# A change to a kernel

A Trainium2 kernel in Tile for eight cores. Each change is traced through the code before it is run; then its result is given, and at the end why.

## The reference

~~~python
import jax, jax.numpy as jnp
from jax import lax
import numpy as np
D_MODEL = 1024
BATCH = 1
SEQ = 1024
DEPTH = 1
MIX_WIDTH = D_MODEL
ATT_WIDTH = MIX_WIDTH // 2
GMLP_WIDTH = MIX_WIDTH - ATT_WIDTH
ATT_HEAD_DIM = 64
N_ATT_HEADS = ATT_WIDTH // ATT_HEAD_DIM
N_GMLP_GROUPS = 8
GMLP_GROUP_DIM = GMLP_WIDTH // N_GMLP_GROUPS
CHUNK = 128
Q_BLOCK = 128
D_FF = 2816
CONV_WIDTH = 3
EPS = 1e-6
Q_END = ATT_WIDTH
K_END = 2 * ATT_WIDTH
V_END = 3 * ATT_WIDTH
U_END = V_END + GMLP_WIDTH
G_END = U_END + GMLP_WIDTH
IN_COLS = G_END + N_ATT_HEADS
kernel_name = "fox_gmlp_convffn_hybrid"
def rmsnorm(x, gain):
    xf = x.astype(jnp.float32)
    y = xf * lax.rsqrt(jnp.mean(xf * xf, axis=-1, keepdims=True) + EPS)
    return y.astype(x.dtype) * gain
def forgetting_attention(q, k, v, log_f):
    B, S, H, Dh = q.shape
    nb = S // Q_BLOCK
    c = jnp.cumsum(log_f, axis=1)
    c_k = c.transpose(0, 2, 1)[:, :, None, :]
    key_pos = jnp.arange(S)
    qb = q.reshape(B, nb, Q_BLOCK, H, Dh).transpose(1, 0, 2, 3, 4)
    cb = c.reshape(B, nb, Q_BLOCK, H).transpose(1, 0, 3, 2)
    pb = key_pos.reshape(nb, Q_BLOCK)
    scale = Dh ** -0.5
    def block(args):
        qi, ci, pi = args
        logits = jnp.einsum('bqhd,bkhd->bhqk', qi, k).astype(jnp.float32) * scale
        logits = logits + ci[..., None] - c_k
        causal = pi[:, None] >= key_pos[None, :]
        logits = jnp.where(causal, logits, -jnp.inf)
        p = jax.nn.softmax(logits, axis=-1).astype(v.dtype)
        return jnp.einsum('bhqk,bkhd->bqhd', p, v)
    out = lax.map(block, (qb, cb, pb))
    return out.transpose(1, 0, 2, 3, 4).reshape(B, S, H * Dh)
def chunked_spatial_gating(u, vg, v_gain, w_s, b_s):
    B, S, G, Dg = u.shape
    nc = S // CHUNK
    vg = rmsnorm(vg, v_gain.reshape(G, Dg))
    vc = vg.reshape(B, nc, CHUNK, G, Dg)
    w = w_s * jnp.tril(jnp.ones((CHUNK, CHUNK), dtype=w_s.dtype))
    mixed = jnp.einsum('gij,bnjgd->bnigd', w, vc) + b_s.T[None, None, :, :, None]
    return (u * mixed.reshape(B, S, G, Dg)).reshape(B, S, G * Dg)
def conv_ffn(x, w_up, conv_w, conv_b, w_down):
    h = x @ w_up
    h = lax.conv_general_dilated(
        h, conv_w[:, None, :], window_strides=(1,),
        padding=[(CONV_WIDTH - 1, 0)],
        dimension_numbers=('NWC', 'WIO', 'NWC'),
        feature_group_count=h.shape[-1]) + conv_b
    a, g = jnp.split(h, 2, axis=-1)
    return (jax.nn.silu(g) * a) @ w_down
def setup_float32(seed: int = 0) -> dict:
    key = jax.random.key(0)
    ks = jax.random.split(key, 16)
    f32 = jnp.float32
    x = jax.random.normal(ks[0], (BATCH, SEQ, D_MODEL), f32)
    norm_mix_g = 1.0 + 0.02 * jax.random.normal(ks[1], (DEPTH, D_MODEL), f32)
    w_in = jax.random.normal(ks[2], (DEPTH, D_MODEL, IN_COLS), f32) * D_MODEL ** -0.5
    b_forget = 2.0 + 0.5 * jax.random.normal(ks[3], (DEPTH, N_ATT_HEADS), f32)
    gmlp_norm_g = 1.0 + 0.02 * jax.random.normal(ks[4], (DEPTH, GMLP_WIDTH), f32)
    w_spatial = jax.random.normal(ks[5], (DEPTH, N_GMLP_GROUPS, CHUNK, CHUNK), f32) * CHUNK ** -0.5
    b_spatial = 1.0 + 0.1 * jax.random.normal(ks[6], (DEPTH, N_GMLP_GROUPS, CHUNK), f32)
    w_out = jax.random.normal(ks[7], (DEPTH, MIX_WIDTH, D_MODEL), f32) * MIX_WIDTH ** -0.5
    norm_ffn_g = 1.0 + 0.02 * jax.random.normal(ks[8], (DEPTH, D_MODEL), f32)
    w_up = jax.random.normal(ks[9], (DEPTH, D_MODEL, 2 * D_FF), f32) * D_MODEL ** -0.5
    conv_w = jax.random.normal(ks[10], (DEPTH, CONV_WIDTH, 2 * D_FF), f32) * CONV_WIDTH ** -0.5
    conv_b = 0.01 * jax.random.normal(ks[11], (DEPTH, 2 * D_FF), f32)
    w_down = jax.random.normal(ks[12], (DEPTH, D_FF, D_MODEL), f32) * D_FF ** -0.5
    norm_final_g = 1.0 + 0.02 * jax.random.normal(ks[13], (D_MODEL,), f32)
    return {"x": x, "norm_mix_g": norm_mix_g, "w_in": w_in, "b_forget": b_forget,
            "gmlp_norm_g": gmlp_norm_g, "w_spatial": w_spatial, "b_spatial": b_spatial,
            "w_out": w_out, "norm_ffn_g": norm_ffn_g, "w_up": w_up, "conv_w": conv_w,
            "conv_b": conv_b, "w_down": w_down, "norm_final_g": norm_final_g}
def reference_float32(x, norm_mix_g, w_in, b_forget, gmlp_norm_g, w_spatial, b_spatial,
              w_out, norm_ffn_g, w_up, conv_w, conv_b, w_down, norm_final_g):
    B, S, _ = x.shape
    h = x
    for layer in range(DEPTH):
        xn = rmsnorm(h, norm_mix_g[layer])
        proj = xn @ w_in[layer]
        q = proj[..., :Q_END].reshape(B, S, N_ATT_HEADS, ATT_HEAD_DIM)
        k = proj[..., Q_END:K_END].reshape(B, S, N_ATT_HEADS, ATT_HEAD_DIM)
        v = proj[..., K_END:V_END].reshape(B, S, N_ATT_HEADS, ATT_HEAD_DIM)
        log_f = jax.nn.log_sigmoid(
            (proj[..., G_END:] + b_forget[layer]).astype(jnp.float32))
        att = forgetting_attention(q, k, v, log_f)
        uv = jax.nn.gelu(proj[..., V_END:G_END])
        u = uv[..., :GMLP_WIDTH].reshape(B, S, N_GMLP_GROUPS, GMLP_GROUP_DIM)
        vg = uv[..., GMLP_WIDTH:].reshape(B, S, N_GMLP_GROUPS, GMLP_GROUP_DIM)
        sg = chunked_spatial_gating(u, vg, gmlp_norm_g[layer], w_spatial[layer], b_spatial[layer])
        mix = jnp.concatenate([att, sg], axis=-1)
        h = h + mix @ w_out[layer]
        h = h + conv_ffn(rmsnorm(h, norm_ffn_g[layer]), w_up[layer], conv_w[layer],
                         conv_b[layer], w_down[layer])
    return rmsnorm(h, norm_final_g)
_drawn_inputs = setup_float32
def setup_float32(seed=0):
    import zlib
    import numpy as np
    out = dict(_drawn_inputs(seed))
    spreads = {}
    factors = {'norm_mix_g': 3.543,
     'gmlp_norm_g': 8.0,
     'norm_ffn_g': 4.552,
     'conv_b': 22.153,
     'norm_final_g': 7.537}
    for name, (base, spread) in spreads.items():
        noise = np.random.default_rng([zlib.crc32(name.encode()), seed]).standard_normal(out[name].shape)
        drawn = base * np.exp(spread * noise) if base else spread * noise
        out[name] = __import__('jax').numpy.asarray(drawn.astype(out[name].dtype))
    for name, factor in factors.items():
        out[name] = (out[name] * factor).astype(out[name].dtype)
    return out
def setup_inputs():
    return {k: jnp.asarray(v).astype(jnp.bfloat16) for k, v in setup_float32(0).items()}
def reference(**inputs):
    out = reference_float32(**{k: v.astype(jnp.float32) for k, v in inputs.items()})
    return jax.tree.map(lambda v: v.astype(jnp.bfloat16), out)
~~~

## The kernel

This version passes the check below. Parts that the changes do not touch are left out, as marked.

~~~python
import concourse.bass as bass
from concourse import mybir
from concourse.libnrt import PhysicalAddress
from concourse.replica_groups import get_dma_mask_from_physical, logical_to_physical_core_id
from concourse.kernels.custom_comms.mesh import tile_mesh_allgather_device, tile_mesh_alltoall_device
AF = mybir.ActivationFunctionType
ALU = mybir.AluOpType
AX = mybir.AxisListType
BF = mybir.dt.bfloat16
F32 = mybir.dt.float32
G8 = [list(range(8))]
EPS = 1e-6
NEG = -1.0e30
def input_shard_spec():
    eight = ("core_a", "core_b", "hbm")
    return {
        "w_spatial": (None, eight, None, None),
        "b_spatial": (None, eight, None),
        "gmlp_norm_g": (None, eight),
        "b_forget": (None, eight),
    }
def kernel(tc, ins, outs):
    nc = tc.nc
    out = outs[0][0]
    x = ins["x"][0]
    w_in = ins["w_in"][0]
    w_out = ins["w_out"][0]
    w_up = ins["w_up"][0]
    w_down = ins["w_down"][0]
    E = mybir.EngineType
    with tc.sbuf_pool(name="sb", bufs=1) as sb, tc.sbuf_pool(name="wk", bufs=2) as wk, tc.psum_pool(
        name="pp", bufs=8
    ) as pp, tc.manual_schedule(engines={E.PE, E.Activation, E.DVE, E.SP}):
        TAGS = {"ps": 4, "nat": 3, "po": 1}
        def ps(dt=F32, shape=(128, 512), tag="ps"):
            return pp.tile(list(shape), dt, tag=tag, name=tag, bufs=TAGS[tag])
        identf = sb.tile([128, 128], F32, name="identf")
        ident = sb.tile([128, 128], BF, name="ident")
        triu = sb.tile([128, 128], F32, name="triu")
        onesf = sb.tile([128, 128], F32, name="onesf")
        onesb = sb.tile([1, 128], BF, name="onesb")
        maskq = sb.tile([128, 128], BF, name="maskq")
        pairs = sb.tile([128, 128], F32, name="pairs")
        quads = sb.tile([128, 128], F32, name="quads")
        epst = sb.tile([128, 1], F32, name="epst")
        mhalf = sb.tile([128, 64], F32, name="mhalf")
        zb = sb.tile([128, 512], BF, name="zb")
        w_in_sb = sb.tile([128, 8, 321], BF, name="w_in_sb", tag="early0")
        w_out_sb = sb.tile([128, 8, 1024], BF, name="w_out_sb")
        w_up_sb = sb.tile([128, 8, 768], BF, name="w_up_sb")
        w_dn_sb = [sb.tile([128, 3, 1024], BF, name=f"wd{r}") for r in range(6)] + [None, None]
        xt = sb.tile([128, 4, 1024], BF, name="xt", tag="early1")
        xrp = sb.tile([128, 512], BF, name="xrp")
        xr = [sb.tile([128, 512], BF, name=f"xr{h}") for h in range(2)]
        rows = sb.tile([17, 128], BF, name="rows")
        prow = sb.tile([1, 1024 + 65], BF, name="prow")
        cw = sb.tile([4, 768], BF, name="cw")
        wsp = sb.tile([128, 128], BF, name="wsp")
        gate = sb.tile([1, 8], BF, name="gate")
        gatef = sb.tile([1, 1], F32, name="gatef")
        nc.scalar.preload_act_table_set("natural_log_exp_and_others")
        nc.sync.dma_start(out=xt[:, 0, :], in_=x[0:128, :])
        nc.sync.dma_start(out=xt[:, 1, :], in_=x[128:256, :])
        nc.sync.dma_start(out=rows[0:8, :], in_=ins["norm_mix_g"][0].rearrange("(t p) -> t p", p=128))
        nc.sync.dma_start(out=xt[:, 2, :], in_=x[256:384, :])
        nc.sync.dma_start(out=rows[8:16, :], in_=ins["norm_ffn_g"][0].rearrange("(t p) -> t p", p=128))
        nc.sync.dma_start(out=rows[16:17, :], in_=ins["b_spatial"][0])
        nc.sync.dma_start(out=xt[:, 3, :], in_=x[384:512, :])
        pid = nc.sync.partition_id()
        ff0 = (pid * 384 - ((pid + 1) >> 3) * 256).with_bounds(min_val=0, max_val=2432)
        nc.vector.memset(zb[:], 0.0)
        nc.vector.memset(identf[:], 0.0)
        nc.gpsimd.memset(mhalf[:], -0.5)
        nc.vector.memset(onesf[:], 1.0)
        nc.vector.memset(onesb[:], 1.0)
        nc.vector.memset(epst[:], EPS)
        nc.gpsimd.affine_select(out=identf[:], in_=identf[:], compare_op=ALU.not_equal, fill=1.0, base=0,
                                pattern=[[-1, 128]], channel_multiplier=1)
        nc.vector.tensor_copy(ident[:], identf[:])
        nc.gpsimd.affine_select(out=maskq[:], in_=zb[:, 0:128], compare_op=ALU.is_ge, fill=NEG, base=0,
                                pattern=[[-1, 128]], channel_multiplier=1)
        nc.gpsimd.affine_select(out=triu[:], in_=onesf[:], compare_op=ALU.is_ge, fill=0.0, base=0,
                                pattern=[[1, 128]], channel_multiplier=-1)
        for m, n in ((pairs, 64), (quads, 32)):
            for a in range(0, 128, n):
                nc.gpsimd.tensor_copy(m[a:a + n, :].rearrange("p (b f) -> p b f", f=n),
                                      identf[a:a + n, a:a + n].unsqueeze(1).to_broadcast([n, 128 // n, n]))
        def load_xrp():
            for c in range(2):
                nc.sync.dma_start(out=xrp[c * 64:(c + 1) * 64, :],
                                  in_=x[bass.ds(pid * 64 + 512, 64), c * 512:(c + 1) * 512])
        def load_xr(h):
            v = x[bass.ds(pid * 64 + h * 512, 64), :].rearrange("(q p) (c n) -> c p q n", q=2, c=4)
            for c in range(4):
                nc.sync.dma_start(out=xr[h][c * 32:(c + 1) * 32, :].rearrange("p (q n) -> p q n", q=2), in_=v[c])
        w_in_v = w_in.rearrange("(t p) c -> p t c", p=128)
        def load_w_in():
            nc.sync.dma_start(out=w_in_sb[:, :, 320:321], in_=w_in_v[:, :, bass.ds(pid + 2560, 1)])
            for dst, src in ((128, 1536), (192, 2048), (256, 1024), (0, 0), (64, 512)):
                nc.sync.dma_start(out=w_in_sb[:, :, dst:dst + 64], in_=w_in_v[:, :, bass.ds(pid * 64 + src, 64)])
        nc.gpsimd.dma_start(out=prow[:, 0:64], in_=ins["gmlp_norm_g"][:, :])
        nc.gpsimd.dma_start(out=prow[:, 64:65], in_=ins["b_forget"][:, :])
        nc.gpsimd.dma_start(out=wsp[:], in_=ins["w_spatial"][0, 0])
        nc.gpsimd.dma_start(out=prow[:, 65:65 + 1024], in_=ins["norm_final_g"][:].unsqueeze(0))
        def load_cw():
            for a in range(2):
                nc.sync.dma_start(out=cw[0:3, a * 384:(a + 1) * 384],
                                  in_=ins["conv_w"][0][:, bass.ds(ff0 + a * 2816, 384)])
                nc.sync.dma_start(out=cw[3:4, a * 384:(a + 1) * 384],
                                  in_=ins["conv_b"][0:1, bass.ds(ff0 + a * 2816, 384)])
        def load_w_out(r0, r1):
            for r in range(r0, r1, 4):
                for a in range(2):
                    w_o = w_out[a * 512 + r * 64:a * 512 + r * 64 + 256, :].rearrange("(r p) n -> p r n", p=64)
                    nc.sync.dma_start(out=w_out_sb[a * 64:(a + 1) * 64, r:r + 4], in_=w_o)
        def load_w_up(a):
            w_up_v = w_up.rearrange("(t p) c -> p t c", p=128)
            nc.sync.dma_start(out=w_up_sb[:, :, a * 384:(a + 1) * 384],
                              in_=w_up_v[:, :, bass.ds(ff0 + a * 2816, 384)])
        def load_w_dn(r0, r1):
            for r in range(r0, r1):
                if r >= 6:
                    w_dn_sb[r] = sb.tile([128, 3, 1024], BF, name=f"wd{r}", tag=f"early{r - 6}")
                if r < 7:
                    nc.sync.dma_start(out=w_dn_sb[r][:, 0:2, :],
                                      in_=w_down[r * 384:r * 384 + 256, :].rearrange("(t p) n -> p t n", p=128))
                    nc.sync.dma_start(out=w_dn_sb[r][:, 2, :], in_=w_down[r * 384 + 256:r * 384 + 384, :])
                else:
                    nc.sync.dma_start(out=w_dn_sb[r][:, 2, :], in_=w_down[2688:2816, :])
        def hold(i, ap):
            nc.sync.dma_start(out=gate[:, i:i + 1], in_=ap)
        par = sb.tile([128, 17], F32, name="par")
        bc65 = sb.tile([128, 65], F32, name="bc65")
        wsT = sb.tile([128, 128], BF, name="wsT")
        def params0():
            p0 = ps()
            nc.tensor.matmul(p0[:, 0:17], lhsT=rows[:], rhs=ident[0:17, 0:17], start=True, stop=True)
            nc.vector.tensor_copy(par[:], p0[:, 0:17])
        def params1():
            p1 = ps()
            nc.tensor.matmul(p1[:, 0:65], lhsT=onesb[:], rhs=prow[:, 0:65], start=True, stop=True)
            nc.vector.tensor_scalar(bc65[:, 0:64], p1[:, 0:64], 8.0, None, ALU.mult)
            nc.vector.tensor_copy(bc65[:, 64:65], p1[:, 64:65])
            p2 = ps(BF, (128, 1024))
            nc.tensor.transpose(p2[:, 0:128], wsp[:], ident[:])
            nc.vector.tensor_tensor(wsT[:], p2[:, 0:128], triu[:], ALU.mult)
        qa = sb.tile([66, 1024], BF, name="qa")
        ka = sb.tile([66, 1024], BF, name="ka")
        vaug = sb.tile([128, 8, 65], BF, name="vaug")
        uv = sb.tile([128, 8, 128], BF, name="uv")
        z = sb.tile([128, 8], F32, name="z")
        nlf = sb.tile([128, 8], F32, name="nlf")
        pref = sb.tile([128, 9], F32, name="pref")
        chl = sb.tile([128, 8, 2], BF, name="chl")
        mixN = [sb.tile([128, 4, 128], BF, name=f"mixN{h}") for h in range(2)]
        mixT = [sb.tile([128, 512], BF, name=f"mixT{h}") for h in range(2)]
        mixr = [sb.tile([128, 8, 64], BF, name=f"mixr{h}") for h in range(2)]
        h2 = [sb.tile([128, 512], F32, name=f"h2_{h}") for h in range(2)]
        hs0 = sb.tile([128, 512], BF, name="hs0")
        hs = [sb.tile([128, 512], BF, name=f"hsend{h}") for h in range(2)]
        xT = [sb.tile([128, 8, 512], BF, name=f"xT{h}", tag=f"xT{h}") for h in range(2)]
        rsr = [sb.tile([128, 8, 64], F32, name=f"rsr{h}") for h in range(2)]
        hr = [sb.tile([128, 8, 512], BF, name=f"hrecv{h}") for h in range(2)]
        hc = sb.tile([128, 6, 2 + 1024], BF, name="hc")
        acts = [sb.tile([128, 3, 512], BF, name=f"acts{h}") for h in range(2)]
        actr = [sb.tile([128, 8, 3, 64], BF, name=f"actr{h}") for h in range(2)]
        osend = [sb.tile([128, 2, 256], BF, name=f"os{h}") for h in range(2)]
        gfinq = sb.tile([128, 256], BF, name="gfinq")
        cwT = sb.tile([128, 6, 4], F32, name="cwT")
        def fills():
            nc.vector.memset(pref[:, 0:1], 0.0)
            nc.gpsimd.memset(qa[64:66, :], 1.0)
            nc.gpsimd.memset(vaug[:, :, 64:65], 1.0)
            nc.gpsimd.memset(hc[:, :, 0:2], 0.0)
        def rstd(dst, ms):
            nc.scalar.activation(dst, ms, AF.Ln, bias=epst[:])
            nc.scalar.activation(dst, dst, AF.Exp, scale=-0.5)
        def rstd_pool(dst, ms, dim=1):
            nc.vector.tensor_scalar(dst, ms, EPS * dim, None, ALU.add)
            nc.gpsimd.tensor_tensor(dst, dst, mhalf[:, 0:dst.shape[-1]], ALU.pow)
        def mean_sq(src, s1):
            junk = wk.tile([128, 512], BF, name="junk2", tag="junk2")
            nc.scalar.activation(junk[:, 0:src.shape[-1]], src, AF.Square, scale=1.0 / 32, accum_out=s1)
        def row_rstd(s1, pr, act=True):
            p = ps(tag="nat")
            nc.tensor.matmul(p[:, 0:1], lhsT=pr[:], rhs=s1[:], start=True, stop=True)
            s3 = wk.tile([128, 1], F32, name="s3", tag="s3")
            if act:
                rstd(s3[:], p[:, 0:1])
            else:
                rstd_pool(s3[:], p[:, 0:1])
            return s3
        nts = {}
        def nt_hn(key, src, s3):
            nts[key] = wk.tile([128, 512], BF, name="hn", tag="hn")
            nc.vector.tensor_scalar(nts[key][:], src, s3[:], None, ALU.mult)
        def nt_tr(key):
            tp = ps(BF, (128, 4, 2, 64), "nat")
            for d in range(4):
                nc.tensor.transpose(tp[:, d], nts[key][:, d * 128:(d + 1) * 128], ident[:])
            nts[key] = tp
        def nt_ev(key, gain, dst):
            nc.vector.tensor_tensor(dst.rearrange("p (c d f) -> p d c f", c=2, d=4), nts[key][:],
                                    gain.rearrange("p (c d) -> p d c", c=2).unsqueeze(3).to_broadcast(
                                        [128, 4, 2, 64]), ALU.mult)
        def gather(dst, src):
            tile_mesh_allgather_device(tc, dst, src, "R p f -> S p R f", replica_groups=G8)
        xs = {}
        def x_sq(t):
            junk = wk.tile([128, 1024], BF, name="junk4", tag="ptT", bufs=3)
            s1 = wk.tile([128, 1], F32, name="s1x", tag="s1x", bufs=4)
            s3 = wk.tile([128, 1], F32, name="s3x", tag="s3x", bufs=4)
            nc.scalar.activation(junk[:], xt[:, t, :], AF.Square, scale=1.0 / 32, accum_out=s1[:])
            rstd(s3[:], s1[:])
            xs[t] = s3
        def x_hn(t):
            hn = wk.tile([128, 1024], BF, name="hn4", tag="pt", bufs=3)
            nc.vector.tensor_scalar(hn[:], xt[:, t, :], xs[t][:], None, ALU.mult)
            xs[t] = hn
        def x_tr(t):
            tp = ps(BF, (128, 8, 128))
            for k in range(8):
                nc.tensor.transpose(tp[:, k], xs[t][:, k * 128:(k + 1) * 128], ident[:])
            xs[t] = tp
        def x_ev(t):
            nc.vector.tensor_tensor(xT[0][:, :, t * 128:(t + 1) * 128], xs[t][:],
                                    par[:, 0:8].unsqueeze(2).to_broadcast([128, 8, 128]), ALU.mult)
        def stage0_send(h):
            nt_ev("x", par[:, 0:8], hs0[:])
            tile_mesh_allgather_device(tc, xT[h][:].rearrange("p k (r f) -> p k r f", r=8),
                                       hs0[:].rearrange("p (k f) -> p k f", k=8), "R p k f -> S p k R f",
                                       replica_groups=G8)
        def warm(n, src, tag="ps"):
            p = ps(tag=tag)
            for i in range(n):
                nc.tensor.matmul(p[:], lhsT=zb[:, 0:128], rhs=src, start=(i == 0), stop=(i == n - 1))
        pns = {}
        def nat(h, t, k0=0, k1=8):
            if t % 2 == 0 and k0 == 0:
                pns[h, t // 2] = ps(F32, (128, 2, 193), "nat")
            pn = pns[h, t // 2]
            for kt in range(k0, k1):
                nc.tensor.matmul(pn[:, t % 2, :], lhsT=xT[h][:, kt, t * 128:(t + 1) * 128],
                                 rhs=w_in_sb[:, kt, 128:321], start=(kt == 0), stop=(kt == 7))
        def zadd(h, tt):
            T = 4 * h + 2 * tt
            nc.vector.tensor_scalar(z[:, T:T + 2], pns[h, tt][:, :, 192], bc65[:, 64:65], None, ALU.add)
        def vcopy(h):
            for tt in range(2):
                T = 4 * h + 2 * tt
                nc.vector.tensor_copy(vaug[:, T:T + 2, 0:64], pns[h, tt][:, :, 128:192])
        def gelu(h, tt):
            T = 4 * h + 2 * tt
            nc.scalar.activation(uv[:, T:T + 2, :], pns[h, tt][:, :, 0:128], AF.Gelu_apprx_tanh)
        def qk(h, k0, k1):
            if k0 == 0:
                pns[h, "q"] = ps()
            for kt in range(k0, k1):
                nc.tensor.matmul(pns[h, "q"][:], lhsT=w_in_sb[:, kt, 0:128], rhs=xT[h][:, kt, :],
                                 start=(kt == 0), stop=(kt == 7))
        def qk_out(h, i):
            cols = slice(h * 512, h * 512 + 512)
            pq = pns[h, "q"]
            if i == 0:
                nc.scalar.mul(qa[0:64, cols], pq[0:64, :], 0.125)
            else:
                nc.scalar.copy(ka[0:64, cols], pq[64:128, :])
        def forget1(h):
            t4 = slice(4 * h, 4 * h + 4)
            ab = wk.tile([128, 4], F32, name="ab", tag="ab")
            ex = wk.tile([128, 4], F32, name="ex", tag="ex")
            ln = wk.tile([128, 4], F32, name="ln", tag="ln")
            mn = wk.tile([128, 4], F32, name="mn", tag="mn")
            nc.vector.tensor_scalar(mn[:], z[:, t4], 0.0, None, ALU.min)
            nc.vector.scalar_tensor_tensor(ab[:], mn[:], 2.0, z[:, t4], ALU.mult, ALU.subtract)
            nc.scalar.activation(ex[:], ab[:], AF.Exp)
            nc.scalar.activation(ln[:], ex[:], AF.Ln, bias=1.0)
            pns[h, "f"] = (ln, mn)
        def forget2(h):
            t4 = slice(4 * h, 4 * h + 4)
            ln, mn = pns[h, "f"]
            nc.vector.tensor_tensor(nlf[:, t4], ln[:], mn[:], ALU.subtract)
            nc.vector.tensor_tensor_scan(pref[:, 4 * h + 1:4 * h + 5], onesf[:, 0:4], nlf[:, t4],
                                         pref[:, 4 * h:4 * h + 1], ALU.mult, ALU.add)
        def forget3(h):
            t4 = slice(4 * h, 4 * h + 4)
            pc = ps()
            nc.tensor.matmul(pc[:, 0:4], lhsT=triu[:], rhs=nlf[:, t4], start=True, stop=False)
            nc.tensor.matmul(pc[:, 0:4], lhsT=onesf[:], rhs=pref[:, t4], start=False, stop=True)
            nc.vector.tensor_copy(chl[:, t4, 0], pc[:, 0:4])
            nc.vector.tensor_tensor(chl[:, t4, 1], pc[:, 0:4], chl[:, t4, 0], ALU.subtract)
        def crow_mm(h):
            pr = ps()
            for t in range(4):
                nc.tensor.matmul(pr[64:66, t * 128:(t + 1) * 128], lhsT=chl[:, 4 * h + t, :], rhs=ident[:],
                                 start=True, stop=True)
            pns[h, "c"] = pr
        def crow_out(h):
            nc.vector.tensor_copy(ka[64:66, h * 512:h * 512 + 512], pns[h, "c"][64:66, :])
        vns = [None, None]
        def gmlp1a_v(h):
            t4 = slice(4 * h, 4 * h + 4)
            sq = wk.tile([128, 4, 64], F32, name="sq", tag="sq")
            nc.gpsimd.tensor_tensor(sq[:], uv[:, t4, 64:128], uv[:, t4, 64:128], ALU.mult)
            sg_ss = wk.tile([128, 4], F32, name="sg_ss", tag="sg_ss")
            nc.vector.reduce_sum(sg_ss[:], sq[:], axis=AX.X)
            pns[h, "ss"] = sg_ss
            vg = wk.tile([128, 4, 64], F32, name="vg", tag="vg")
            nc.gpsimd.tensor_tensor(vg[:], uv[:, t4, 64:128], bc65[:, 0:64].unsqueeze(1).to_broadcast([128, 4, 64]),
                                    ALU.mult)
            pns[h, "vg"] = vg
        def gmlp1a_s(h):
            rs = wk.tile([128, 4], F32, name="sg_rs", tag="sg_rs")
            rstd_pool(rs[:], pns[h, "ss"][:], 64)
            pns[h, "rs"] = rs
        def gmlp1b(h):
            vns[h] = wk.tile([128, 4, 64], BF, name="vn", tag="vn")
            nc.gpsimd.tensor_tensor(vns[h][:], pns[h, "vg"][:],
                                    pns[h, "rs"][:].unsqueeze(2).to_broadcast([128, 4, 64]), ALU.mult)
        def gmlp2(h):
            t4 = slice(4 * h, 4 * h + 4)
            pm = ps(F32, (128, 4, 64), "nat")
            nc.tensor.matmul(pm[:], lhsT=wsT[:], rhs=vns[h][:], start=True, stop=True)
            nc.vector.scalar_tensor_tensor(mixN[h][:, :, 64:128], pm[:], par[:, 16:17], uv[:, t4, 0:64], ALU.add,
                                           ALU.mult)
        pts, ptTs, pos = {}, {}, [None, None]
        def att_s(h, i):
            T = 4 * h + i
            parts = []
            for c in range(h + 1):
                w = 512 if c < h else (i + 1) * 128
                p = ps()
                nc.tensor.matmul(p[:, 0:w], lhsT=qa[:, T * 128:T * 128 + 128], rhs=ka[:, c * 512:c * 512 + w],
                                 start=True, stop=(c < h))
                if c == h:
                    nc.tensor.matmul(p[:, w - 128:w], lhsT=ident[:], rhs=maskq[:], start=False, stop=True)
                parts.append((p, c, w))
            pts[h, i] = parts
        def att_m(h, i, part=None):
            if part in (None, 0):
                pts[h, i, "m"] = wk.tile([128, 2], F32, name="mx", tag="mx", bufs=4)
            mx = pts[h, i, "m"]
            for p, c, w in pts[h, i]:
                if part in (None, c):
                    nc.vector.reduce_max(mx[:, c:c + 1], p[:, 0:w], axis=AX.X, negate=True)
            if h and part in (None, 1):
                nc.vector.tensor_tensor(mx[:, 0:1], mx[:, 0:1], mx[:, 1:2], ALU.min)
        def att_e(h, i):
            pt = wk.tile([128, 1024], BF, name="pt", tag="pt", bufs=3)
            for p, c, w in pts[h, i]:
                nc.scalar.activation(pt[:, c * 512:c * 512 + w], p[:, 0:w], AF.Exp, bias=pts[h, i, "m"][:, 0:1])
            pts[h, i] = pt
        def att_t(h, i):
            n = 4 * h + i + 1
            tp = ps(BF, (128, 1024), "nat" if h else "ps")
            for j in range(n):
                nc.tensor.transpose(tp[:, j * 128:(j + 1) * 128], pts[h, i][:, j * 128:(j + 1) * 128], ident[:])
            pts[h, i] = tp
        def att_c(h, i):
            n = 4 * h + i + 1
            pT = wk.tile([128, 1024], BF, name="ptT", tag="ptT", bufs=3)
            if h and i < 1:
                nc.scalar.copy(pT[:, 0:n * 128], pts[h, i][:, 0:n * 128])
            else:
                nc.vector.tensor_copy(pT[:, 0:n * 128], pts[h, i][:, 0:n * 128])
            ptTs[h, i] = pT
        def att_v(h, i):
            n = 4 * h + i + 1
            if i == 0:
                pos[h] = ps(F32, (128, 4, 65), "po")
            if h and i == 3:
                pos[h] = pos[h], ps(F32, (128, 4, 65), "nat")
            p = pos[h][1] if h and i == 3 else pos[h]
            for j in range(n):
                nc.tensor.matmul(p[:, i, :], lhsT=ptTs[h, i][:, j * 128:(j + 1) * 128], rhs=vaug[:, j, :],
                                 start=(j == 0), stop=(j == n - 1))
        def finish_att(h, t0=0, t1=4):
            p = pos[h] if not isinstance(pos[h], tuple) else pos[h][1 if t0 == 3 else 0]
            rec = wk.tile([128, 4], F32, name="rec", tag="rec")
            nc.vector.reciprocal(rec[:, t0:t1], p[:, t0:t1, 64])
            nc.vector.tensor_tensor(mixN[h][:, t0:t1, 0:64], p[:, t0:t1, 0:64],
                                    rec[:, t0:t1].unsqueeze(2).to_broadcast([128, t1 - t0, 64]), ALU.mult)
        def finish_mix(h, t0=0, t1=4):
            tp = ps(BF, (128, 4, 128))
            for t in range(t0, t1):
                nc.tensor.transpose(tp[:, t, :], mixN[h][:, t, :], ident[:])
            nc.vector.tensor_copy(mixT[h][:].rearrange("p (a b) -> p a b", a=4)[:, t0:t1], tp[:, t0:t1])
        def exchange1(h):
            tile_mesh_alltoall_device(tc, mixr[h][:], mixT[h][:].rearrange("p (s f) -> p s f", s=8),
                                      "R p S f -> S p R f", replica_groups=G8)
        sent = {}
        hns = {}
        s1s, s3s = [None, None], [None, None]
        def stage3_p(h, q):
            return s1s[h][q][:, 0:256] if h else s1s[h][0][:, q * 256:(q + 1) * 256]
        def stage3_x(h):
            s1s[h] = [ps() for _ in range(1 + h)]
            for i, p in enumerate(s1s[h]):
                n = 512 // (1 + h)
                nc.tensor.matmul(p[:, 0:n], lhsT=ident[:], rhs=xr[h][:, i * n:(i + 1) * n], start=True, stop=False)
        def stage3_mm(h, q, r0=0, r1=8):
            for r in range(r0, r1):
                for c in range(4):
                    nc.tensor.matmul(stage3_p(h, q)[c * 32:(c + 1) * 32, :],
                                     lhsT=mixr[h][:, r, q * 32:(q + 1) * 32],
                                     rhs=w_out_sb[:, r, c * 256:(c + 1) * 256], start=False,
                                     stop=(r == 7 and (h == 1 or q == 1)), tile_position=(0, c * 32))
        def stage3_hn(h, q=None):
            if q is None:
                hns[h] = wk.tile([128, 512], BF, name="hn", tag="hn")
                nc.vector.tensor_copy(hns[h][:], s1s[h][0][:])
            else:
                if q == 0:
                    hns[h] = wk.tile([128, 512], BF, name="hn", tag="hn")
                nc.vector.tensor_copy(hns[h][:, q * 256:(q + 1) * 256], stage3_p(h, q))
        def stage3_sq(h):
            s3s[h] = wk.tile([128, 2], F32, name="s12", tag="s12")
            for q in range(2):
                mean_sq(hns[h][:, q * 256:(q + 1) * 256], s3s[h][:, q:q + 1])
        def stage3_h2(h):
            n = 512 // (1 + h)
            for i, p in enumerate(s1s[h]):
                nc.scalar.copy(h2[h][:, i * n:(i + 1) * n], p[:, 0:n])
        def stage3_tr(h, q):
            tp = ps(BF, (128, 2, 4, 32), "nat")
            for j in range(2):
                nc.tensor.transpose(tp[:, j], hns[h][:, q * 256 + j * 128:q * 256 + j * 128 + 128], ident[:])
            nts[h, q] = tp
        def stage3_ev(h, q):
            g = par[:, 8:16].rearrange("p (c j) -> p j c", c=4).unsqueeze(3).to_broadcast([128, 2, 4, 32])
            nc.vector.tensor_tensor(hs[h][:, q * 256:(q + 1) * 256].rearrange("p (j c r) -> p j c r", j=2, c=4),
                                    nts[h, q][:], g, ALU.mult)
        def stage3_rs(h):
            p = ps(tag="nat")
            if h == 0:
                sp = wk.tile([128, 2, 32], F32, name="sp", tag="sp")
# ... lines 437 to 440 left out
            else:
                nc.tensor.matmul(p[:, 0:2], lhsT=quads[:], rhs=s3s[h][:], start=True, stop=True)
                rsb = wk.tile([128, 2], F32, name="s32", tag="s32")
                rstd_pool(rsb[:], p[:, 0:2])
            s3s[h] = rsb
        def stage3_rs1(h):
            rsb = wk.tile([128, 64], F32, name="rsb", tag="rsb")
            rstd(rsb[:], s3s[h][:, 0:64])
            s3s[h] = rsb
        def stage3_rs2(h):
            sp = wk.tile([128, 2, 32], F32, name="sp", tag="sp")
            nc.vector.tensor_tensor(sp[0:32], quads[0:32, 0:32].unsqueeze(1).to_broadcast([32, 2, 32]),
                                    s3s[h][0:32].unsqueeze(2).to_broadcast([32, 2, 32]), ALU.mult)
            p = ps(tag="nat")
            nc.tensor.matmul(p[:, 0:64], lhsT=onesf[0:32, :], rhs=sp[0:32], start=True, stop=True)
            rsb = wk.tile([128, 64], F32, name="rsb", tag="rsb")
            nc.vector.tensor_copy(rsb[:], p[:, 0:64])
            s3s[h] = rsb
        def stage3_send(cc, h):
            sent[h] = cc.remote_dma_broadcast_einops(hr[h][:], hs[h][:], remote_sem=cc.sems[0],
                                                             repeat="R p f -> S p R f")
        def stage3_send2(cc, h):
            i1 = cc.remote_dma_broadcast_einops(rsr[h][:], s3s[h][:], remote_sem=cc.sems[1],
                                                repeat="R p f -> S p R f")
            cc.wait_inc(cc.sems[0], sent[h], acquire=[hr[h][:]])
            cc.wait_inc(cc.sems[1], i1, acquire=[rsr[h][:]])
        def conv_params():
            pw = ps()
            for ct in range(6):
                nc.tensor.matmul(pw[:, ct * 4:ct * 4 + 4], lhsT=cw[:, ct * 128:ct * 128 + 128], rhs=ident[0:4, 0:4],
                                 start=True, stop=True)
            nc.vector.tensor_copy(cwT[:].rearrange("p a b -> p (a b)"), pw[:, 0:24])
        def gain_params():
            pg = ps()
            for c in range(4):
                nc.tensor.matmul(pg[c * 32:(c + 1) * 32, 0:256], lhsT=onesb[:, 0:32],
                                 rhs=prow[:, 65 + c * 256:65 + (c + 1) * 256], start=True, stop=True)
            nc.scalar.copy(gfinq[:], pg[:, 0:256])
        ys = {}
        ups = {}
        def up_mm(h, ft, a, k0=0, k1=8):
            c0 = a * 384 + ft * 128
            if k0 == 0:
                ups[h, ft, a] = ps()
            for kt in range(k0, k1):
                nc.tensor.matmul(ups[h, ft, a][:], lhsT=w_up_sb[:, kt, c0:c0 + 128],
                                 rhs=hr[h][:].rearrange("p R (q j c r) -> p c j R q r", q=2, j=2, c=4)[:, kt // 2, kt % 2],
                                 start=(kt == 0), stop=(kt == 7))
        def up_hc(h, ft, a):
            b = 2 + h * 512
            nc.vector.tensor_tensor(hc[:, a * 3 + ft, b:b + 512], ups[h, ft, a][:],
                                    rsr[h][:].rearrange("p r f -> p (r f)"), ALU.mult)
        def up_y0(h, ft, a):
            b = 2 + h * 512
            ct = a * 3 + ft
            y0 = wk.tile([128, 512], BF, name="y0", tag="y0")
            y1 = wk.tile([128, 512], BF, name="y1", tag="y1")
            nc.scalar.activation(y0[:], hc[:, ct, b:b + 512], AF.Identity, scale=cwT[:, ct, 2:3],
                                 bias=cwT[:, ct, 3:4])
            nc.scalar.mul(y1[:], hc[:, ct, b - 1:b + 511], cwT[:, ct, 1:2])
            ys[h, ft, a] = y0, y1
        def up_y12(h, ft, a):
            b = 2 + h * 512
            ct = a * 3 + ft
            y0, y1 = ys[h, ft, a]
            y2 = wk.tile([128, 512], BF, name="y2", tag="y2")
            nc.vector.tensor_scalar(y2[:], hc[:, ct, b - 2:b + 510], cwT[:, ct, 0:1], None, ALU.mult)
            nc.vector.tensor_tensor(y0[:], y0[:], y1[:], ALU.add)
            nc.vector.tensor_tensor(y2[:], y2[:], y0[:], ALU.add)
            ys[h, ft, a] = y2
        early = [(a, k) for a in (1, 0) for k in range(8)]
        def fill(n):
            for a, k in early[:n]:
                up_mm(0, 0, a, k, k + 1)
            del early[:n]
        def up_a(h, ft, a):
            up_mm(h, ft, a)
            up_hc(h, ft, a)
            up_y0(h, ft, a)
        def glu_s(h, ft):
            sl = wk.tile([128, 512], BF, name="sl", tag="sl")
            nc.scalar.activation(sl[:], ys[h, ft, 1][:], AF.Silu)
            ys[h, ft, 1] = sl
        def glu_m(h, ft):
            nc.vector.tensor_tensor(acts[h][:, ft, :], ys[h, ft, 1][:], ys[h, ft, 0][:], ALU.mult)
        def exchange3(h):
            tile_mesh_alltoall_device(tc, actr[h][:], acts[h][:].rearrange("p t (s f) -> p t s f", s=8),
                                      "R p t S f -> S p R t f", replica_groups=G8)
        fin = {}
        def stage5(key, rs=range(8), ts=(0, 1, 2)):
# ... lines 531 to 534 left out
            for r in rs:
                for t in ts:
                    if r == 7 and t < 2:
                        continue
                    for c in range(4):
                        nc.tensor.matmul(p[c * 32:(c + 1) * 32, 0:256], lhsT=actr[h][:, r, t, q * 32:q * 32 + 32],
                                         rhs=w_dn_sb[r][:, t, c * 256:(c + 1) * 256], start=(r == 0 and t == 0),
                                         stop=(r == 7 and t == 2), tile_position=(0, c * 32))
        def stage5_sq(key):
            h, q = key
            h3 = wk.tile([128, 256], F32, name="h3", tag="pt", bufs=3)
            s1 = wk.tile([128, 1], F32, name="s1", tag="s1")
            nc.vector.tensor_tensor(h3[:], fin[key][:, 0:256], h2[h][:, q * 256:(q + 1) * 256], ALU.add)
            mean_sq(h3[:], s1[:])
            fin[key] = (h3, s1)
        def stage5_out(key):
            h, q = key
            h3, s1 = fin[key]
            s3 = row_rstd(s1, quads, h == 1)
            nc.vector.scalar_tensor_tensor(osend[h][:, q, :], h3[:], s3[:], gfinq[:], ALU.mult, ALU.mult)
        arrive = [xT[h][:].rearrange("p r (q n) -> q p r n", q=2) for h in range(2)]
        def send_root(cc, keys):
# ... lines 557 to 566 left out
                    for h, q in waits:
                        cc.wait_inc(cc.sems[2 + 2 * h + q], 96, acquire=[arrive[h][q]])
        def store(key):
            h, q = key
            o = out[h * 512:(h + 1) * 512, :].rearrange("(r q p) (c n) -> q c p r n", q=2, p=32, c=4)[q]
            for c in range(4):
                nc.sync.dma_start(
                    out=o[c], in_=arrive[h][q][c * 32:(c + 1) * 32])
        fills()
        warm(8, zb[:])
        x_sq(0)
        x_sq(1)
        x_hn(0)
        params0()
        x_tr(0)
        load_xrp()
        load_w_in()
        x_sq(2)
        x_hn(1)
        x_tr(1)
        x_ev(0)
        warm(2, zb[:])
        x_sq(3)
        x_hn(2)
        x_tr(2)
        x_ev(1)
        warm(2, zb[:])
        xr1s = wk.tile([128, 1], F32, name="s1", tag="s1")
        mean_sq(xrp[:], xr1s[:])
        x_hn(3)
        x_tr(3)
        x_ev(2)
        xr1s = row_rstd(xr1s, pairs)
        params1()
        nat(0, 0)
        nat(0, 1)
        x_ev(3)
        nt_hn("x", xrp[:], xr1s)
        nat(0, 2)
        nat(0, 3)
        nt_tr("x")
        zadd(0, 0)
        zadd(0, 1)
        forget1(0)
        stage0_send(1)
        load_cw()
        load_w_out(0, 4)
        load_xr(0)
        load_xr(1)
        hold(0, hs0[0:1, 0:1])
        load_w_out(4, 8)
        load_w_up(1)
        qk(0, 0, 6)
        forget2(0)
        forget3(0)
        qk(0, 6, 8)
        crow_mm(0)
        nc.scalar.preload_act_table_set("gelu_apprx_tanh_and_others")
        qk_out(0, 0)
        qk_out(0, 1)
        crow_out(0)
        gelu(0, 0)
        gelu(0, 1)
        nc.scalar.preload_act_table_set("natural_log_exp_and_others")
        conv_params()
        warm(1, zb[:])
        att_s(0, 0)
        att_s(0, 1)
        att_m(0, 0)
        att_e(0, 0)
        att_s(0, 2)
        att_m(0, 1)
        att_e(0, 1)
        att_s(0, 3)
        nat(1, 0)
        att_m(0, 2)
        att_e(0, 2)
        att_m(0, 3)
        att_e(0, 3)
# ... lines 646 to 650 left out
        att_c(0, 0)
        nat(1, 1)
        att_t(0, 1)
        att_c(0, 1)
# ... lines 655 to 660 left out
        att_v(0, 2)
        nat(1, 2, 0, 3)
        zadd(1, 0)
        att_v(0, 3)
        gmlp2(0)
        nat(1, 2, 3, 8)
        finish_att(0)
        nat(1, 3, 0, 6)
        finish_mix(0)
        exchange1(0)
# ... lines 671 to 673 left out
        load_w_dn(0, 1)
        nat(1, 3, 6, 8)
        zadd(1, 1)
        forget1(1)
        qk(1, 0, 6)
        forget2(1)
        forget3(1)
        nc.scalar.preload_act_table_set("gelu_apprx_tanh_and_others")
        qk(1, 6, 8)
        stage3_x(0)
# ... lines 684 to 687 left out
        crow_out(1)
        gelu(1, 0)
        gelu(1, 1)
        nc.scalar.preload_act_table_set("natural_log_exp_and_others")
        stage3_mm(0, 0, 2, 8)
        stage3_mm(0, 1)
# ... lines 694 to 729 left out
        att_e(1, 3)
        nc.scalar.preload_act_table_set("silu_and_others")
        att_v(1, 0)
        att_t(1, 2)
# ... lines 734 to 749 left out
        exchange1(1)
        nc.sync.dma_start(out=gatef[:], in_=rsr[0][0:1, 0, 0:1])
        load_w_dn(1, 3)
        hold(3, mixr[1][0:1, 0, 0:1])
# ... lines 754 to 809 left out
            def act_send(i, t0, t1):
                return cc.remote_dma_broadcast_einops(
                    actr[1][:, :, t0:t1, :], acts[1][:, t0:t1, :].rearrange("p t (s f) -> p t s f", s=8),
                    remote_sem=cc.sems[i], rearrange="R p t S f -> S p R t f")
# ... lines 814 to 862 left out
~~~

## The check

Each version is built for the chip and then run in the instruction-level simulator with its race detector on. The run must end, and the outputs must be finite and agree with the reference within bounds. A version can fail by a data race, a semaphore race, a deadlock, NaN or inf, wrong values, a read of memory that it has not written, or a refusal by the build. The simulator fills memory that was never written with NaN and refuses most reads of bytes that still belong to an earlier tile. Tile gives a tile its slot at its first write; tiles of one tag take their slots in the order in which the code first writes them, while other ready work may be reordered; a deadlock over slots is found when the kernel is built.

## Change 1, to the kernel above

~~~diff
--- before.py
+++ after.py
@@ -52,20 +52,19 @@
         xt = sb.tile([128, 4, 1024], BF, name="xt", tag="early1")
         xrp = sb.tile([128, 512], BF, name="xrp")
         xr = [sb.tile([128, 512], BF, name=f"xr{h}") for h in range(2)]
-        rows = sb.tile([17, 128], BF, name="rows")
+        rows = sb.tile([8, 128], BF, name="rows")
+        rows2 = sb.tile([9, 128], BF, name="rows2")
         prow = sb.tile([1, 1024 + 65], BF, name="prow")
         cw = sb.tile([4, 768], BF, name="cw")
         wsp = sb.tile([128, 128], BF, name="wsp")
         gate = sb.tile([1, 8], BF, name="gate")
         gatef = sb.tile([1, 1], F32, name="gatef")
-        nc.scalar.preload_act_table_set("natural_log_exp_and_others")
+        nc.scalar.dma_start(out=rows[:], in_=ins["norm_mix_g"][0].rearrange("(t p) -> t p", p=128))
         nc.sync.dma_start(out=xt[:, 0, :], in_=x[0:128, :])
         nc.sync.dma_start(out=xt[:, 1, :], in_=x[128:256, :])
-        nc.sync.dma_start(out=rows[0:8, :], in_=ins["norm_mix_g"][0].rearrange("(t p) -> t p", p=128))
-        nc.sync.dma_start(out=xt[:, 2, :], in_=x[256:384, :])
-        nc.sync.dma_start(out=rows[8:16, :], in_=ins["norm_ffn_g"][0].rearrange("(t p) -> t p", p=128))
-        nc.sync.dma_start(out=rows[16:17, :], in_=ins["b_spatial"][0])
-        nc.sync.dma_start(out=xt[:, 3, :], in_=x[384:512, :])
+        nc.scalar.dma_start(out=xt[:, 2, :], in_=x[256:384, :])
+        nc.scalar.dma_start(out=xt[:, 3, :], in_=x[384:512, :])
+        nc.scalar.preload_act_table_set("natural_log_exp_and_others")
         pid = nc.sync.partition_id()
         ff0 = (pid * 384 - ((pid + 1) >> 3) * 256).with_bounds(min_val=0, max_val=2432)
         nc.vector.memset(zb[:], 0.0)
@@ -97,11 +96,16 @@
         def load_w_in():
             nc.sync.dma_start(out=w_in_sb[:, :, 320:321], in_=w_in_v[:, :, bass.ds(pid + 2560, 1)])
             for dst, src in ((128, 1536), (192, 2048), (256, 1024), (0, 0), (64, 512)):
+                if dst == 192:
+                    load_xrp()
                 nc.sync.dma_start(out=w_in_sb[:, :, dst:dst + 64], in_=w_in_v[:, :, bass.ds(pid * 64 + src, 64)])
         nc.gpsimd.dma_start(out=prow[:, 0:64], in_=ins["gmlp_norm_g"][:, :])
         nc.gpsimd.dma_start(out=prow[:, 64:65], in_=ins["b_forget"][:, :])
         nc.gpsimd.dma_start(out=wsp[:], in_=ins["w_spatial"][0, 0])
         nc.gpsimd.dma_start(out=prow[:, 65:65 + 1024], in_=ins["norm_final_g"][:].unsqueeze(0))
+        def load_rows2():
+            nc.sync.dma_start(out=rows2[0:8, :], in_=ins["norm_ffn_g"][0].rearrange("(t p) -> t p", p=128))
+            nc.sync.dma_start(out=rows2[8:9, :], in_=ins["b_spatial"][0])
         def load_cw():
             for a in range(2):
                 nc.sync.dma_start(out=cw[0:3, a * 384:(a + 1) * 384],
@@ -134,11 +138,13 @@
         wsT = sb.tile([128, 128], BF, name="wsT")
         def params0():
             p0 = ps()
-            nc.tensor.matmul(p0[:, 0:17], lhsT=rows[:], rhs=ident[0:17, 0:17], start=True, stop=True)
-            nc.vector.tensor_copy(par[:], p0[:, 0:17])
+            nc.tensor.matmul(p0[:, 0:8], lhsT=rows[:], rhs=ident[0:8, 0:8], start=True, stop=True)
+            nc.vector.tensor_copy(par[:, 0:8], p0[:, 0:8])
         def params1():
             p1 = ps()
             nc.tensor.matmul(p1[:, 0:65], lhsT=onesb[:], rhs=prow[:, 0:65], start=True, stop=True)
+            nc.tensor.matmul(p1[:, 65:74], lhsT=rows2[:], rhs=ident[0:9, 0:9], start=True, stop=True)
+            nc.vector.tensor_copy(par[:, 8:17], p1[:, 65:74])
             nc.vector.tensor_scalar(bc65[:, 0:64], p1[:, 0:64], 8.0, None, ALU.mult)
             nc.vector.tensor_copy(bc65[:, 64:65], p1[:, 64:65])
             p2 = ps(BF, (128, 1024))
@@ -249,6 +255,20 @@
             for tt in range(2):
                 T = 4 * h + 2 * tt
                 nc.vector.tensor_copy(vaug[:, T:T + 2, 0:64], pns[h, tt][:, :, 128:192])
+        def gelu_s(h, tt):
+            px = pns[h, tt][:, :, 0:128]
+            g = wk.tile([128, 2, 128], F32, name="ge", tag="ge")
+            nc.scalar.activation(g[:], px, AF.Square, scale=0.044715 ** 0.5)
+            nc.vector.scalar_tensor_tensor(g[:], g[:], 1.0, px, ALU.add, ALU.mult)
+            pns[h, tt, "g"] = g
+        def gelu_e(h, tt):
+            g = pns[h, tt, "g"]
+            nc.scalar.activation(g[:], g[:], AF.Exp, scale=-2 * 0.7978845608028654)
+        def gelu_d(h, tt):
+            g = pns[h, tt, "g"]
+            T = 4 * h + 2 * tt
+            nc.vector.tensor_scalar(g[:], g[:], 1.0e30, 1.0, ALU.min, ALU.add)
+            nc.vector.tensor_tensor(uv[:, T:T + 2, :], pns[h, tt][:, :, 0:128], g[:], ALU.divide)
         def gelu(h, tt):
             T = 4 * h + 2 * tt
             nc.scalar.activation(uv[:, T:T + 2, :], pns[h, tt][:, :, 0:128], AF.Gelu_apprx_tanh)
@@ -579,36 +599,41 @@
         x_hn(0)
         params0()
         x_tr(0)
-        load_xrp()
         load_w_in()
+        load_rows2()
         x_sq(2)
         x_hn(1)
         x_tr(1)
         x_ev(0)
         warm(2, zb[:])
+        xr1s = wk.tile([128, 1], F32, name="s1", tag="s1")
+        mean_sq(xrp[:], xr1s[:])
         x_sq(3)
         x_hn(2)
         x_tr(2)
         x_ev(1)
         warm(2, zb[:])
-        xr1s = wk.tile([128, 1], F32, name="s1", tag="s1")
-        mean_sq(xrp[:], xr1s[:])
+        xr1s = row_rstd(xr1s, pairs)
         x_hn(3)
         x_tr(3)
+        nat(0, 0)
         x_ev(2)
-        xr1s = row_rstd(xr1s, pairs)
-        params1()
-        nat(0, 0)
+        nt_hn("x", xrp[:], xr1s)
         nat(0, 1)
         x_ev(3)
-        nt_hn("x", xrp[:], xr1s)
+        nt_tr("x")
+        gelu_s(0, 0)
         nat(0, 2)
+        stage0_send(1)
+        gelu_e(0, 0)
+        params1()
+        gelu_d(0, 0)
         nat(0, 3)
-        nt_tr("x")
         zadd(0, 0)
         zadd(0, 1)
         forget1(0)
-        stage0_send(1)
+        gelu_s(0, 1)
+        gelu_e(0, 1)
         load_cw()
         load_w_out(0, 4)
         load_xr(0)
@@ -619,15 +644,12 @@
         qk(0, 0, 6)
         forget2(0)
         forget3(0)
+        gelu_d(0, 1)
         qk(0, 6, 8)
         crow_mm(0)
-        nc.scalar.preload_act_table_set("gelu_apprx_tanh_and_others")
         qk_out(0, 0)
         qk_out(0, 1)
         crow_out(0)
-        gelu(0, 0)
-        gelu(0, 1)
-        nc.scalar.preload_act_table_set("natural_log_exp_and_others")
         conv_params()
         warm(1, zb[:])
         att_s(0, 0)
~~~

### Trace

1. Hunks in order.
 a. `rows` shrinks to [8,128]; new `rows2` is [9,128]. The `norm_mix_g` load and `xt[:, 2]`, `xt[:, 3]` move to `nc.scalar.dma_start`, ahead of the table preload.
 b. `load_xrp()` is called inside `load_w_in` at `dst == 192`; `load_rows2` is new.
 c. `params0` fills `par[:, 0:8]`; `params1` adds a matmul into `p1[:, 65:74]` and fills `par[:, 8:17]`.
 d. New `gelu_s`, `gelu_e`, `gelu_d` use tag `ge`, F32 [128,2,128], two slots.
 e. The opening sequence is reordered: `row_rstd`, `nt_hn`, `nt_tr`, `stage0_send(1)` come earlier, `params1` later.
 f. `gelu(0, 0)`, `gelu(0, 1)` and their two table preloads are removed; `gelu_d(0, 1)` follows `forget3(0)`.

2. Hunk a, parameter rows. `rows[:]` has K=8 against `ident[0:8, 0:8]`, giving columns 0..7. `rows2[0:8]` holds `norm_ffn_g` and row 8 holds `b_spatial`, so columns 65..73 of `p1` become `par` 8..16. Readers use `par[:, 0:8]` (x_ev, nt_ev), `par[:, 8:16]` (stage3_ev) and `par[:, 16:17]` (gmlp2). `stage0_send(1)` now precedes `params1`, but it reads only columns 0:8, which `params0` wrote. Every column is written before its reader.

3. The second `start=True` in `p1`: does it damage columns 0..64? The Trainium skill's PSUM page says `first_mm` clears bits over the bank, not data. The first group is a finished single matmul, so its data survives. Likewise `nat(0,1)` starts in the bank of `nat(0,0)` only after that group's kt=7. Closed.

4. Loads. ACT DMAs are plain HWDGE copies with no cast. `x_sq(2)` and `x_sq(3)` read what those DMAs write, a dependency Tile tracks by tile access. `load_xrp` is defined before the call and reached once, on the second trip of the tuple (dst=192). SP issues it before the later `mean_sq(xrp)`. `pid` is on SP, as before.

5. Slot order of `ps` (4): warm #1, p0 #2, x_tr0 #3, x_tr1 #4, warm #5, x_tr2 #6, warm #7, x_tr3 #8, p1 #9, p2 #10. It is enough for each that all tiles up to the fourth before it are released: for #6 p0 copied; for #7 `x_ev(0)`; for #8 `x_ev(1)`; for #9 warm #5; for #10 `x_ev(2)`. All of these precede in DVE order, and none waits on the later PE work. No cycle.

6. Slot order of `nat` (3): `row_rstd` p #1, `pns[0,0]` #2, `nt_tr` tp #3, `pns[0,1]` #4. #4 needs one release: `rstd` reads #1 on ACT right after the matmul, before `gelu_s(0,0)`. The next, `pns[1,0]`, can use the slot of #3, which `nt_ev` frees in `stage0_send(1)`, earlier on DVE. No cycle.

7. Engine order across the new mix.
 PE: row_rstd, x_tr(3), nat(0,0), nat(0,1), nt_tr, nat(0,2), params1, nat(0,3).
 DVE: x_hn(3), x_ev(2), nt_hn, x_ev(3), gelu_s multiply, nt_ev, params1 copies, gelu_d.
 ACT: Square for xrp, x_sq(3), rstd, gelu Square, gelu Exp.
 `nt_hn` waits for `s3`; `nt_tr` waits for `nt_hn`; `gelu_s` waits for `nat(0,1)`, which needs `x_ev(1)`; `nat(0,2)` needs `x_ev(2)`. The gelu Square waits for PE, the multiply for the Square, the Exp for the multiply. Each arrow goes forward. For tt=1, `gelu_d(0,1)` stands after the `forget3` copies, which wait for PE matmuls placed before `qk(0, 6, 8)`. Closed.

8. Bank hazards: while `gelu_s(0,0)` reads `pns[0,0]`, PE writes `pns[0,1]`, a different tile and bank. ACT and DVE accesses to `pns[0,0]` form a chain, and `vcopy` or `zadd` beside them is in Tile's same-bank tracking. Closed.

9. Operands: `scalar_tensor_tensor(g, g, 1.0, px)` and the divide each have one PSUM input, within the one-tensor limit. Outputs are SBUF, that of `scalar_tensor_tensor` in place on equal patterns. The Trainium skill does not say whether the divide ALU operation is refused in `tensor_tensor`; small doubt remains.

10. Space: growth is 256 + 2×1024 = 2304 bytes. Printed `sb` tiles: constants 4640; early0 6144 and early1 8192; w_out 16384, w_up 12288, wd 36864; xrp and xr 3072; rows to gatef about 4290; par, bc65, wsT about 606; qa, ka 4096; vaug, uv 3088; small 160; mix tiles 6144; h2 4096; hs 3072; xT 16384; rsr 4096; hr 16384; hc 12312; acts and actr 12288; osend 2048; gfinq, cwT 608: about 177256. `wk`: junk2 and hn 4096, pt and ptT 12288, sq and vg 4096, vn 1024, sp and rsb 1024, y0, y1, y2, sl 8192, small tags about 1088: 31808. Sum 209064, with growth 211368, against about 208 KiB. It fits by about 1600 bytes, left-out tags excepted.

11. Tables: Square, Exp and Ln already run under `natural_log_exp_and_others` in the passing code. h=1 keeps its own gelu preload and return. Closed.

12. The formula. g = (1 + 0.044715 x²)·x, then exp(-1.59577 g), then x/(1+e). This is x·sigmoid(2u), the tanh gelu, so the mathematics agrees.

13. Range of the exponential: can `gelu_e` overflow? `norm_mix_g` is scaled by 3.543 and `w_in` has variance 1/1024, so x has spread near 3.54. At x = -10.2: 1 + 0.044715·104 = 5.65, g = -57.6, exponent 92, above fp32's 88.7. Below about -10.05 (2.83 spreads, about 0.23 % of entries) e is inf. One `g` tile has 128·2·128 = 32768 entries, so about 75 of them overflow. The write `nc.scalar.activation(g[:], g[:], AF.Exp, ...)` puts inf into SBUF.

14. Does the clamp repair it? `tensor_scalar(g, g, 1.0e30, 1.0, ALU.min, ALU.add)` turns inf into 1e30 and x/1e30 is a negligible finite value. The output stays right, and positive x gives e=0 and x/1. The clamp runs one instruction after the inf is stored. The check lists NaN or inf as a failure, so an intermediate inf in a written tile is exposed if instruction results are tested.

15. Weighing: ordering, slots, parameters and formula close. Space is tight but fits as far as printed. The one certain event on every schedule is the inf written by `gelu_e(0, 0)`, before the `ALU.min` of `gelu_d`. If only final outputs are tested for finiteness, the clamp saves the version. The forecast leans to a failure by inf on the way.

Verdict before the run: it produces NaN or inf (chance of passing: 42 in 100).

### Result

The version produced NaN or inf.

~~~text
concourse.bass_interp.WorkerFailure: Worker process crashed during simulation: 1 (exit code 1), 2 (exit code 1), 3 (exit code 1), 4 (exit code 1), 5 (exit code 1), 6 (exit code 1), 7 (exit code 1), 8 (exit code 1)
Worker 1 raised bass_rust.NonfiniteError: dt.float32@ge_341_set:[[256, 128], [1, 256]]_acted has 83 nonfinite elements, 0.2532958984375%
(The other workers' errors are in this exception's `raised`, and on stderr.)
~~~

## Trying a fix

Step 13 found this fault. Worker 1 reports tile `ge_341` at the activation's write: 83 of 128·256 = 32768 entries, 0.2533 %, against about 75 forecast. The bound must act before `AF.Exp`, so it belongs in `gelu_s`, which serves both calls.

~~~diff
--- before.py
+++ after.py
@@ -261,4 +261,5 @@
             nc.scalar.activation(g[:], px, AF.Square, scale=0.044715 ** 0.5)
             nc.vector.scalar_tensor_tensor(g[:], g[:], 1.0, px, ALU.add, ALU.mult)
+            nc.vector.tensor_scalar(g[:], g[:], -40.0, None, ALU.max)
             pns[h, tt, "g"] = g
         def gelu_e(h, tt):
~~~

With g at least -40 the exponent is at most 63.83 and the exponential at most about 5.3e27, finite in fp32. Entries are changed only below x near -9, where the gelu is negligible either way. The new instruction works in place in SBUF, adds no tile and stands between the multiply and the Exp on DVE. The remaining risk is a race or wrong values later in the run, which the stop at `ge_341` hid. Chance of passing: 88 in 100.

The patched version stopped with an error in the simulator.

~~~text
concourse.bass_interp.WorkerFailure: Worker process crashed during simulation: 1 (exit code 1), 2 (exit code 1), 3 (exit code 1), 4 (exit code 1), 5 (exit code 1), 6 (exit code 1), 7 (exit code 1), 8 (exit code 1)
Worker 1 raised NotImplementedError: DVE TensorTensor wait:S[DVE_88]>=25 out=[dt.bfloat16@uv_174_set:[[1024, 128], [1, 256]]] in=[dt.float32@nat_315_set:[[386, 128], [193, 2], [1, 128]], dt.float32@ge_341_set:[[256, 128], [1, 256]]] op=AluOpType.divide  layer=timed_kernel: divide has no VectorE implementation on trn2 (neuron-cc rejects it); use GpSimd
(The other workers' errors are in this exception's `raised`, and on stderr.)
~~~

### A second try, on top of the first

The first fault is gone: worker 1 passes the Exp on `ge_341`, and a second fault that it hid now shows. The message names a VectorE TensorTensor with `op=AluOpType.divide`, inputs `nat_315` and `ge_341`, output `uv_174`, and says that divide has no VectorE implementation on trn2. That is the last line of `gelu_d`, added by change 1; step 9 left this point open. The message suggests GpSimd, but the first input is `pns[h, tt]`, a PSUM tile, and the Trainium skill's PSUM page bars GpSimd from PSUM, so the line cannot move there as it stands. The repair can supply x/(1+e) from VectorE operations. `finish_att` already does this with `reciprocal` and `ALU.mult`. No other printed line uses `ALU.divide`, and both tt calls share this one.

~~~diff
--- before.py
+++ after.py
@@ -270,5 +270,6 @@
             T = 4 * h + 2 * tt
             nc.vector.tensor_scalar(g[:], g[:], 1.0e30, 1.0, ALU.min, ALU.add)
-            nc.vector.tensor_tensor(uv[:, T:T + 2, :], pns[h, tt][:, :, 0:128], g[:], ALU.divide)
+            nc.vector.reciprocal(g[:], g[:])
+            nc.vector.tensor_tensor(uv[:, T:T + 2, :], pns[h, tt][:, :, 0:128], g[:], ALU.mult)
         def gelu(h, tt):
             T = 4 * h + 2 * tt
~~~

After the clamp, 1+e lies between 1 and about 5.3e27, so its reciprocal is finite and at least about 1.9e-28, a normal fp32 number. The product with x is the same gelu up to rounding. The reciprocal works in place in SBUF, adds no tile and keeps one PSUM input in the multiply. What remains is a race or a wrong value later in the run, since both stops came before the attention of h=0. Chance of passing: 87 in 100.

The patched version passed the check.

The run confirms that the bound before the Exp and the reciprocal with a multiply together pass; the patched version was not run on a chip. Neither hunk was tested without the other in a run that passed. It cures both faults: no inf is formed and no divide reaches VectorE. It gives up nothing of the change, but adds two DVE instructions per `tt` and leaves the `ALU.min` idle. The `ALU.max` could equally stand at the head of `gelu_e`.

## Why change 1 failed

The check tests what an activation writes into an intermediate tile, so a later bound does not excuse a nonfinite store there; the first message shows this. The `ALU.min` with 1.0e30 stands in `gelu_d`, after the store. The first kernel used `AF.Gelu_apprx_tanh` on PSUM, so it formed no explicit exponential for the gelu and needed no quotient.

The second rule is that VectorE on trn2 has no divide, as the second message states. It cannot be met by changing the engine of that line alone, because one input lies in PSUM.

On a chip the later min would turn the inf into 1e30 and the quotient into about zero, so to the inf only the checker objects; this was not run there. The divide is another matter: by the message, neuron-cc rejects it.

The trace in hindsight. The forecast was right, and step 13 decided it. Step 14 correctly placed the clamp after the store (it is the next instruction on that tile, though `params1`, or `forget2` and `forget3` for tt=1, stand between), but its "positive x gives e=0 and x/1" is false: at x = 1, g is 1.0447 and e is about 0.19; e vanishes only for large x. Step 5's "All of these precede in DVE order" is false for #9, for which it names warm #5, written on PE and read by nothing on DVE.

The first result settles step 14's open doubt for an activation's write, which is tested even in an intermediate tile, and shows that the build took the space of step 10, since the crash came during simulation. Step 9's "small doubt" about the divide was a real second fault: the build let it through, and the simulator refused it once the inf was gone. Step 15 did not carry that doubt forward, and the forecast of the first try missed it too. Two of step 15's sentences are therefore false: the inf was not the one certain event, and the clamp would not have saved the version had only final outputs been tested, because the simulator would still have refused the divide. The pass of the patched version bears out the ordering, slots, parameters and formula for this check.

To carry over. When a fused activation is rewritten as an explicit Exp, compute the largest exponent from the input scales and check that any clamp stands before the Exp, because this check also tests intermediate tiles, as the message shows. Check too that the engine named has each ALU operation of the rewrite: VectorE on trn2 has no divide, so use `reciprocal` and a multiply there.
